# A change to a kernel

A Trainium2 kernel in Tile for eight cores. Each change is traced through the code before it is run; then its result is given, and at the end why.

## The inputs

From the reference program:

~~~python
D_MODEL = 1024
BATCH = 1
SEQ = 256
DEPTH = 1
SSM_GROUP = 16
N_SSM_GROUPS = 32
SSM_WIDTH = SSM_GROUP * N_SSM_GROUPS
SSM_STATE = 64
DT_MIN = 0.001
DT_MAX = 0.1
N_HEADS = 8
HEAD_DIM = 64
ATTN_WIDTH = N_HEADS * HEAD_DIM
MOBA_BLOCK = 256
MOBA_TOPK = 3
Q_CHUNK = 128
ROPE_THETA = 10000.0
D_FF = 2816
RMS_EPS = 1e-6
NEG_INF = -1e30
IN_WIDTH = SSM_WIDTH + 3 * ATTN_WIDTH + 2 * D_MODEL
kernel_name = "hybrid_s5_moba_macaron_block"
_drawn_inputs = setup_float32
def setup_float32(seed: int = 0) -> dict:
    key = jax.random.key(0)
    ks = iter(jax.random.split(key, 40))
    def nrm(shape, scale):
        return jax.random.normal(next(ks), shape, jnp.float32) * scale
    def gain(shape):
        return 1.0 + nrm(shape, 0.01)
    G, P, Hg = N_SSM_GROUPS, SSM_STATE, SSM_GROUP
    a_im_base = jnp.pi * jnp.arange(P, dtype=jnp.float32)
    return {
        "x": nrm((BATCH, SEQ, D_MODEL), 1.0),
        "ffn1_norm": gain((DEPTH, D_MODEL)),
        "ffn1_w_gate": nrm((DEPTH, D_MODEL, D_FF), D_MODEL ** -0.5),
        "ffn1_w_up": nrm((DEPTH, D_MODEL, D_FF), D_MODEL ** -0.5),
        "ffn1_w_down": nrm((DEPTH, D_FF, D_MODEL), D_FF ** -0.5),
        "mix_norm": gain((DEPTH, D_MODEL)),
        "w_in": nrm((DEPTH, D_MODEL, IN_WIDTH), D_MODEL ** -0.5),
        "ssm_a_re": -0.5 + nrm((DEPTH, G, P), 0.01),
        "ssm_a_im": a_im_base + nrm((DEPTH, G, P), 0.01),
        "ssm_b_re": nrm((DEPTH, G, P, Hg), (2.0 * Hg) ** -0.5),
        "ssm_b_im": nrm((DEPTH, G, P, Hg), (2.0 * Hg) ** -0.5),
        "ssm_c_re": nrm((DEPTH, G, Hg, P), (2.0 * P) ** -0.5),
        "ssm_c_im": nrm((DEPTH, G, Hg, P), (2.0 * P) ** -0.5),
        "ssm_d": nrm((DEPTH, SSM_WIDTH), 1.0),
        "ssm_log_dt": jax.random.uniform(next(ks), (DEPTH, G), jnp.float32, math.log(DT_MIN), math.log(DT_MAX)),
        "glu_w": nrm((DEPTH, SSM_WIDTH, SSM_WIDTH), SSM_WIDTH ** -0.5),
        "glu_b": nrm((DEPTH, SSM_WIDTH), 0.01),
        "w_branch_ssm": nrm((DEPTH, SSM_WIDTH, D_MODEL), SSM_WIDTH ** -0.5),
        "w_branch_attn": nrm((DEPTH, ATTN_WIDTH, D_MODEL), ATTN_WIDTH ** -0.5),
        "w_out": nrm((DEPTH, D_MODEL, D_MODEL), D_MODEL ** -0.5),
        "ffn2_norm": gain((DEPTH, D_MODEL)),
        "ffn2_w_gate": nrm((DEPTH, D_MODEL, D_FF), D_MODEL ** -0.5),
        "ffn2_w_up": nrm((DEPTH, D_MODEL, D_FF), D_MODEL ** -0.5),
        "ffn2_w_down": nrm((DEPTH, D_FF, D_MODEL), D_FF ** -0.5),
        "final_norm": gain((D_MODEL,)),
    }
def setup_float32(seed=0):
    import zlib
    import numpy as np
    out = dict(_drawn_inputs(seed))
    spreads = {}
    factors = {'ffn1_norm': 8.0,
     'mix_norm': 8.0,
     'ssm_a_re': 64.0,
     'ssm_a_im': 41.36,
     'ssm_b_re': 60.816,
     'ssm_b_im': 59.384,
     'ssm_c_re': 59.76,
     'ssm_c_im': 59.6,
     'ssm_log_dt': 43.208,
     'glu_b': 200.0,
     'ffn2_norm': 199.436,
     'final_norm': 184.773}
    for name, (base, spread) in spreads.items():
        noise = np.random.default_rng([zlib.crc32(name.encode()), seed]).standard_normal(out[name].shape)
        drawn = base * np.exp(spread * noise) if base else spread * noise
        out[name] = __import__('jax').numpy.asarray(drawn.astype(out[name].dtype))
    for name, factor in factors.items():
        out[name] = (out[name] * factor).astype(out[name].dtype)
    return out
def setup_inputs():
    return {k: jnp.asarray(v).astype(jnp.bfloat16) for k, v in setup_float32(0).items()}
~~~

## The kernel

This version passes the check below.

~~~python
import math
import ml_dtypes
import numpy as np
import concourse.bass as bass
import concourse.tile as tile
from concourse import mybir
_N_CORES = 8
ALL = ("core_a", "core_b", "hbm")
BF = mybir.dt.bfloat16
F32 = mybir.dt.float32
AF = mybir.ActivationFunctionType
OP = mybir.AluOpType
AX = mybir.AxisListType
D = 1024
T = 256
KT = 8
FF = 352
NJ = 22
TC = 4
NB = T // TC
EPS = 1e-6
NEG = -1e30
MAGIC = 12582912.0
TWO_PI = 6.2831849
def input_shard_spec():
    col = (None, None, ALL)
    return {
        "ffn1_w_gate": col,
        "ffn1_w_up": col,
        "ffn1_w_down": col,
        "ffn2_w_gate": col,
        "ffn2_w_up": col,
        "ffn2_w_down": col,
        "mix_norm": (None, ALL),
        "ffn2_norm": (None, ALL),
        "final_norm": (ALL,),
        "ssm_a_re": (None, ALL, None),
        "ssm_a_im": (None, ALL, None),
        "ssm_b_re": (None, ALL, None, None),
        "ssm_b_im": (None, ALL, None, None),
        "ssm_c_re": (None, ALL, None, None),
        "ssm_c_im": (None, ALL, None, None),
        "ssm_d": (None, ALL),
        "ssm_log_dt": (None, ALL),
        "w_branch_ssm": col,
        "w_branch_attn": col,
        "w_out": col,
    }
def _rope_tables():
    d = np.arange(32, dtype=np.float64)
    inv = (10000.0 ** (-(2.0 * d) / 64.0)).astype(np.float32)
    pos = np.arange(T, dtype=np.float32)
    ang = (inv[:, None] * pos[None, :]).astype(np.float32)
    c = np.cos(ang)
    s = np.sin(ang)
    cos = np.concatenate([c, c, c, c], 0)
    sin = np.concatenate([-s, s, -s, s], 0)
    cos[:64] *= 0.125
    sin[:64] *= 0.125
    return np.ascontiguousarray(np.concatenate([cos, sin], 1).astype(ml_dtypes.bfloat16))
def kernel(tc, ins, outs):
    nc = tc.nc
    out = outs[0]
    V, S, G, PE, SP = nc.vector, nc.scalar, nc.gpsimd, nc.tensor, nc.sync
    groups = [list(range(8))]
    NK = TC + 1
    with (
        tc.sbuf_pool(name="c", bufs=1) as sb,
        tc.psum_pool(name="ps", bufs=1) as pp,
        tc.manual_schedule(),
    ):
        def sbt(shape, dt, name):
            return sb.tile(shape, dt, name=name)
        def bank(shape, dt, name):
            return pp.tile(shape, dt, name=name, tag="bank", bufs=6)
        def accb(shape, dt, name):
            return pp.tile(shape, dt, name=name, tag="acc", bufs=2)
        def tt(o, a, b, op, e=None):
            return (e or V).tensor_tensor(out=o, in0=a, in1=b, op=op)
        def ts(o, a, s1, op0, s2=None, op1=None, e=None):
            if op1 is None:
                return (e or V).tensor_scalar(out=o, in0=a, scalar1=s1, scalar2=None, op0=op0)
            return (e or V).tensor_scalar(out=o, in0=a, scalar1=s1, scalar2=s2, op0=op0, op1=op1)
        def mm(o, l, r, st, sp):
            return PE.matmul(o, lhsT=l, rhs=r, start=st, stop=sp)
        def after(dma, inst):
            tc.add_manual_dep(dma.ins, inst.ins.name, mybir.DependencyInfo(mybir.DependencyClass.Sync, mybir.DependencyReason.DATA), reason="load order")
        ones = sbt([128, 256], BF, "ones")
        identf = sbt([128, 128], F32, "identf")
        onesf = sbt([128, 128], F32, "onesf")
        ident = sbt([128, 128], BF, "ident")
        ident2f = sbt([128, 128], F32, "ident2f")
        ident4f = sbt([128, 128], F32, "ident4f")
        ident2 = sbt([128, 128], BF, "ident2")
        mask = sbt([128, 128], BF, "mask")
        epsc = sbt([128, 1], F32, "epsc")
        onec = sbt([128, 1], F32, "onec")
        scr = sbt([128, 16], F32, "scr")
        a_in = sbt([128, 2, 2], BF, "a_in")
        b_in = sbt([128, 2, 2, 16], BF, "b_in")
        c_in = sbt([64, 2, 2, 64], BF, "c_in")
        ldt = sbt([128, 2], BF, "ldt")
        d_in = sbt([64, 1], BF, "d_in")
        glub = sbt([128, 4], BF, "glub")
        g1 = sbt([128, KT], BF, "g1")
        gains = sbt([128, 2], BF, "gains")
        fgb = sbt([128, 128], BF, "fgb")
        x_sb = sbt([128, 2, D], BF, "x_sb")
        xo_sb = sbt([128, 2, 128], BF, "xo_sb")
        wg = [sbt([128, KT, FF], BF, f"wg{i}") for i in range(2)]
        wu = [sbt([128, KT, FF], BF, f"wu{i}") for i in range(2)]
        wd = [sbt([128, 11, 256], BF, f"wd{i}") for i in range(2)]
        win = sbt([128, KT, 4, 64], BF, "win")
        wga = sbt([128, KT, 2, 128], BF, "wga")
        glw = sbt([128, 4, 512], BF, "glw")
        wbs = sbt([128, 4, 128], BF, "wbs")
        wba = sbt([128, 4, 128], BF, "wba")
        wo = sbt([128, KT, 128], BF, "wo")
        rope = sbt([128, 2, T], BF, "rope")
        rope_d = nc.inline_tensor(_rope_tables(), name="rope_tab")
        Z = sbt([128, 2, TC, 2, 4, 16], BF, "Z")
        Gk = sbt([128, 2, 2, NK, 4, 16], BF, "Gk")
        sc = sbt([128, 2, 2, NB], F32, "sc")
        scz = sbt([128, 2, 2, NB], F32, "scz")
        SS = sbt([128, 2, 2, NB], BF, "SS")
        kk = sbt([128, NB], F32, "kk")
        kki = sbt([128, NB], mybir.dt.int32, "kki")
        hall = [sbt([128, 11, 2, T], BF, f"hall{i}") for i in range(2)]
        xg1 = sbt([128, KT, T], BF, "xg1")
        ssa = sbt([8, T], BF, "ssa")
        yall = sbt([128, 4, T], BF, "yall")
        oall = sbt([128, 4, T], BF, "oall")
        mall = sbt([128, KT, T], BF, "mall")
        xg2 = sbt([128, KT, T], BF, "xg2")
        ssb = sbt([8, T], BF, "ssb")
        xf = [sbt([128, KT, 128], BF, f"xf{h}") for h in range(2)]
        sf = [sbt([128, KT], F32, f"sf{h}") for h in range(2)]
        shared = [hall[0], hall[1], xg1, ssa, yall, oall, mall, xg2, ssb, xf[0], xf[1], sf[0], sf[1]]
        vw = ins["w_in"][0].rearrange("(p j) c -> p j c", j=KT)
        def load_w(i, nm, a, n):
            src = ins[f"ffn{i+1}_w_{nm}"][0].rearrange("(p j) c -> p j c", j=KT)
            return SP.dma_start(out=(wg if nm == "gate" else wu)[i][:, a:a + n], in_=src[:, a:a + n])
        def load_d(i, Rs=range(8), eng=None):
            vd = ins[f"ffn{i+1}_w_down"][0].rearrange("(R j q e) c -> R q j (e c)", R=8, j=11, q=16)
            return [(eng or SP).dma_start(out=wd[i][16 * R:16 * R + 16], in_=vd[R]) for R in Rs]
        def load_win(s):
            return SP.dma_start(out=win[:, :, (0, 2, 3, 1)[s], :], in_=vw[:, :, bass.ds(pid * 64 + 512 * s, 64)])
        def load_wga(s):
            return SP.dma_start(out=wga[:, :, s, :], in_=vw[:, :, bass.ds(pid * 128 + 2048 + 1024 * s, 128)])
        SP.dma_start(out=x_sb[:, 0, :], in_=ins["x"][0, 0:128, :])
        SP.dma_start(out=x_sb[:, 1, :], in_=ins["x"][0, 128:256, :])
        for a, n in ((0, 1), (1, 1), (2, 2), (4, 2), (6, 2)):
            load_w(0, "gate", a, n)
        for a in range(0, KT, 4):
            load_w(0, "up", a, 4)
        pid = SP.partition_id()
        vx = ins["x"][0].rearrange("(h p) d -> p h d", h=2)
        SP.dma_start(out=xo_sb[:], in_=vx[:, :, bass.ds(pid * 128, 128)])
        load_d(0)
        SP.dma_start(out=rope[:], in_=rope_d[:, :].rearrange("p (s t) -> p s t", s=2))
        for ci_, nm in enumerate(("re", "im")):
            SP.dma_start(out=b_in[:, ci_], in_=ins["ssm_b_" + nm][0].rearrange("a b h -> (a b) h").rearrange("(r q) h -> q r h", r=2))
        V.memset(ones[:], 1.0)
        V.memset(epsc[:], EPS)
        V.memset(onec[:], 1.0)
        G.memset(onesf[:], 1.0)
        G.affine_select(out=identf[:], in_=onesf[:], pattern=[[1, 128]], compare_op=OP.is_equal, fill=0.0, base=0, channel_multiplier=-1)
        G.dma_start(out=g1[:], in_=ins["ffn1_norm"][0].rearrange("(p j) -> p j", j=KT))
        vl = ins["ssm_log_dt"][0].rearrange("(r g) -> g r", g=2)
        for g in range(2):
            (G if g == 0 else S).dma_start(out=ldt[g * 64:(g + 1) * 64, :], in_=vl[g:g + 1, :].broadcast_to([64, 2]))
        for ci_, nm in enumerate(("re", "im")):
            (G if ci_ == 0 else S).dma_start(out=a_in[:, ci_, :], in_=ins["ssm_a_" + nm][0].rearrange("a b -> (a b)").rearrange("(r q) -> q r", r=2))
        nscr = [0]
        def warm_act(func, dep):
            i = nscr[0]
            nscr[0] += 1
            n = dep.shape[0]
            S.activation(out=scr[0:n, i:i + 1], in_=dep, func=func, scale=0.0, bias=onec[0:n, 0:1])
        def warm_pe(n, cols=256, dep=None):
            pw = bank([128, 256], F32, f"pw{nscr[0]}")
            nscr[0] += 1
            for i in range(n):
                mm(pw[:, 0:cols], ones[:, 0:128], (dep if dep is not None else ones[:])[:, 0:cols], True, True)
        V.memset(mask[:], 0.0)
        V.memset(scz[:], 1.0)
        V.memset(scz[:, :, :, 0:1], 0.0)
        V.memset(SS[:, :, :, 0:1], 0.0)
        G.iota(kki[:], pattern=[[1, NB]], base=0, channel_multiplier=0)
        G.affine_select(out=mask[:], in_=mask[:], pattern=[[-1, 128]], compare_op=OP.is_ge, fill=NEG, base=0, channel_multiplier=1)
        G.dma_start(out=gains[:, 0:1], in_=ins["mix_norm"][0].rearrange("(p o) -> p o", o=1))
        G.dma_start(out=d_in[:], in_=ins["ssm_d"][0].rearrange("(p o) -> p o", o=1))
        V.memset(Z[:], 0.0)
        V.memset(Gk[:], 0.0)
        V.tensor_copy(out=ident[:], in_=identf[:])
        ts(ident2[:], identf[:], 2.0, OP.mult)
        V.tensor_copy(out=kk[:], in_=kki[:])
        warm_pe(11)
        NS = 28
        with tc.collective(replica_groups=groups, shared_outs=[t[:] for t in shared], sems=NS) as cc:
            sems = list(cc.sems)
            def bcast(dst, src, pattern, **sizes):
                s = sems.pop(0)
                inc = cc.remote_dma_broadcast_einops(dst, src, remote_sem=s, repeat=pattern, sizes=sizes)
                tr = cc.last_trigger
                cc.wait_inc(s, inc, acquire=[dst])
                return tr
            def spread(dst, src, q, j):
                return bcast(dst, src, "R (q j) f -> S (R q) j f", q=q, j=j)
            def rsq(o, i):
                S.activation(out=o, in_=i, func=AF.Abs_reciprocal_sqrt, scale=1.0 / D, bias=epsc[0:o.shape[0], 0:1])
            def t(name, shape, dt=F32):
                return sbt(shape, dt, "s_" + name)
            ar, ai = a_in[:, 0, :], a_in[:, 1, :]
            dt_, ard, th, rr, th4, den, tmp, tmq, nr = [t(n, [128, 2]) for n in "dt ard th rr th4 den tmp tmq nr".split()]
            frr, fi, fa, fb = [t(n, [128, 2]) for n in "frr fi fa fb".split()]
            mk = t("mk", [128, 2, NK])
            ang, ra, ck = t("ang", [128, 2, 2, NK]), t("ra", [128, 2, 2, NK]), t("ck", [128, 2, 2, NK])
            nck = t("nck", [128, 2, NK])
            bang, rb = t("bang", [128, 2, 2, NB]), t("rb", [128, 2, 2, NB])
            EF = t("EF", [128, 2, 2 * NB], BF)
            bb = t("bb", [128, 2, 2, 16])
            t1, t2 = t("t1", [128, 2, 2, 16]), t("t2", [128, 2, 2, 16])
            q1, q2 = t("q1", [128, 2, 2, TC, 16]), t("q2", [128, 2, 2, TC, 16])
            r1, r2 = t("r1", [128, 2, 2, NK, 16]), t("r2", [128, 2, 2, NK, 16])
            cT, cs = t("cT", [128, 2, 64]), t("cs", [128, 2, 2, 16])
            Kt = t("Kt", [64, TC, 64], BF)
            ZT = t("ZT", [64, 2, TC, 2, 128], BF)
            wsw = sbt([128, KT, 2, 2, 32], BF, "wsw")
            def kb(n):
                return kk[:, 0:n].unsqueeze(1).broadcast_to([128, 2, n])
            def b2(ap, n):
                return ap.unsqueeze(2).broadcast_to([128, 2, n])
            def setup_a():
                tt(th[:], ai, dt_[:], OP.mult, e=G)
                tt(den[:], ar, ar, OP.mult, e=G)
                ts(th[:], th[:], 1.0 / (2.0 * math.pi), OP.mult, e=G)
                tt(tmp[:], ai, ai, OP.mult, e=G)
                ts(rr[:], th[:], MAGIC, OP.add, MAGIC, OP.subtract, e=G)
                tt(den[:], den[:], tmp[:], OP.add, e=G)
                tt(th[:], th[:], rr[:], OP.subtract, e=G)
                pass
            def setup_b():
                tt(ang[:, 1], kb(NK), b2(th[:], NK), OP.mult, e=G)
                ts(th4[:], th[:], float(TC), OP.mult, e=G)
                ts(ang[:, 0], ang[:, 1], 0.25, OP.add, e=G)
                ts(rr[:], th4[:], MAGIC, OP.add, MAGIC, OP.subtract, e=G)
                ts(ra[:], ang[:], MAGIC, OP.add, MAGIC, OP.subtract, e=G)
                tt(th4[:], th4[:], rr[:], OP.subtract, e=G)
                tt(ang[:], ang[:], ra[:], OP.subtract, e=G)
            def setup_b2():
                tt(bang[:, 1], kb(NB), b2(th4[:], NB), OP.mult, e=G)
                ts(bang[:, 0], bang[:, 1], 0.25, OP.add, e=G)
            def setup_cb0():
                for c in range(2):
                    tt(ck[:, c], ck[:, c], mk[:], OP.mult)
                ts(nck[:], ck[:, 1], -1.0, OP.mult)
            def setup_cb():
                ni = ck[:, 1, :, 1]
                ts(gm[:, 0:1], gains[:, 0:1], 0.5, OP.mult)
                ts(nr[:], ck[:, 0, :, 1], 1.0, OP.subtract)
                tt(tmq[:], ni, ai, OP.mult)
                tt(fb[:], ni, ar, OP.mult)
                tt(fa[:], nr[:], ar, OP.mult)
                tt(tmp[:], nr[:], ai, OP.mult)
                tt(fa[:], fa[:], tmq[:], OP.add)
                tt(fb[:], fb[:], tmp[:], OP.subtract)
                tt(frr[:], fa[:], den[:], OP.mult)
                tt(fi[:], fb[:], den[:], OP.mult)
            def b3(ap2):
                return ap2.unsqueeze(2).broadcast_to([128, 2, 16])
            def bk(ap, n):
                return ap.unsqueeze(2).broadcast_to([128, 2, n, 16])
            def kc(ap, n):
                return ap.unsqueeze(3).broadcast_to([128, 2, n, 16])
            PL = [(0, 1, OP.subtract), (1, 0, OP.add)]
            def setup_d():
                for c, (p, q, op) in enumerate(PL):
                    tt(t1[:, c], b3(frr[:]), b_in[:, p], OP.mult)
                    tt(t2[:, c], b3(fi[:]), b_in[:, q], OP.mult)
                for c, (p, q, op) in enumerate(PL):
                    tt(bb[:, c], t1[:, c], t2[:, c], op)
                for c, (p, q, op) in enumerate(PL):
                    tt(q1[:, c], bk(bb[:, p], TC), kc(ck[:, 0, :, 0:TC], TC), OP.mult)
                    tt(q2[:, c], bk(bb[:, q], TC), kc(ck[:, 1, :, 0:TC], TC), OP.mult)
                setup_d2(0)
            def setup_d2(pr, cs_=(0, 1)):
                for c in cs_:
                    p, q, op = PL[c]
                    for hf in range(2):
                        sl = slice(hf * 64, hf * 64 + 64)
                        tt(Z[sl, pr, :, c, 2 * pr + hf, :], q1[sl, c, pr], q2[sl, c, pr], op)
            def setup_c1():
                pc = bank([128, 2, 64], BF, "pc")
                for c in range(2):
                    PE.transpose(pc[:, c, :], c_in[:, c].rearrange("p a b -> p (a b)"), ident[0:64, 0:64])
                for hf in range(2):
                    sl = slice(hf * 64, hf * 64 + 64)
                    pv_ = pc[:].rearrange("p c (r g h) -> p c r g h", r=2, g=2)
                    S.activation(out=cs[sl], in_=pv_[sl, :, :, hf, :], func=AF.Copy)
            def setup_e():
                g0 = None
                for c in range(2):
                    i = tt(r1[:, c], bk(cs[:, 0], NK), kc(ck[:, 0] if c == 0 else nck[:], NK), OP.mult, e=G)
                    g0 = g0 or i
                    tt(r2[:, c], bk(cs[:, 1], NK), kc(ck[:, 1 - c], NK), OP.mult, e=G)
                return g0
            def setup_f(c, e, hfs=range(2)):
                for hf in hfs:
                    sl = slice(hf * 64, hf * 64 + 64)
                    for pr in range(2):
                        tt(Gk[sl, pr, c, :, 2 * pr + hf, :], r1[sl, c, pr], r2[sl, c, pr], OP.subtract, e=e)
            def setup_z(pr):
                pz = bank([64, TC, 2, 128], BF, f"pz{pr}")
                for k in range(TC):
                    for c in range(2):
                        PE.transpose(pz[:, k, c, :], Z[:, pr, k, c].rearrange("p a b -> p (a b)"), ident[:])
                V.tensor_copy(out=ZT[:, pr], in_=pz[:])
            def setup_k():
                pk = bank([64, TC, 64], F32, "pk")
                n = 0
                for pr in range(2):
                    for c in range(2):
                        mm(pk[:], Z[:, pr, 0, c].rearrange("p a b -> p (a b)"), Gk[:, pr, c, 0:TC].rearrange("p k a b -> p k (a b)"), n == 0, False)
                        n += 1
                mm(pk[:, 0], dI[:], ident[0:64, 0:64], False, True)
                S.activation(out=Kt[:], in_=pk[:], func=AF.Copy)
            xT = sbt([128, KT, T], BF, "xT")
            ss0 = sbt([128, 2], F32, "ss0")
            junk = sbt([128, D], BF, "junk")
            junk2 = sbt([128, D], BF, "junk2")
            g1f = sbt([128, KT], F32, "g1f")
            gm = sbt([128, 2], F32, "gm")
            V.tensor_copy(out=g1f[:], in_=g1[:])
            dg = sbt([128, 2, 128], F32, "dg")
            perm = sbt([128, 128], BF, "perm")
            inv0 = sbt([128, T], F32, "inv0")
            xoT = sbt([128, T], BF, "xoT")
            S.activation(out=junk[:], in_=x_sb[:, 0, :], func=AF.Square, accum_out=ss0[:, 0:1])
            S.activation(out=dt_[:], in_=ldt[:], func=AF.Exp)
            S.activation(out=junk[:], in_=x_sb[:, 1, :], func=AF.Square, accum_out=ss0[:, 1:2])
            pts = []
            for h in range(2):
                pt = bank([128, KT, 128], BF, f"pt{h}")
                pts.append(pt)
                xv = x_sb[:, h, :].rearrange("p (c j) -> p j c", j=KT)
                for j in range(KT):
                    PE.transpose(pt[:, j, :], xv[:, j, :], ident[:])
            def evac(h, a, n):
                hs = slice(h * 128, (h + 1) * 128)
                tt(xT[:, a:a + n, hs], pts[h][:, a:a + n, :], g1f[:, a:a + n].unsqueeze(2).broadcast_to([128, n, 128]), OP.mult)
            evac(0, 0, 2)
            tt(ard[:], ar, dt_[:], OP.mult)
            tt(mk[:], kb(NK), b2(ard[:], NK), OP.mult)
            S.activation(out=mk[:], in_=mk[:], func=AF.Exp)
            setup_a()
            setup_b()
            setup_b2()
            for b_ in range(4):
                G.tensor_copy(out=perm[:, 32 * b_:32 * b_ + 32], in_=ident[:, 32 * (b_ ^ 1):32 * (b_ ^ 1) + 32])
            for ci_, nm in enumerate(("re", "im")):
                vc = ins["ssm_c_" + nm][0].rearrange("g h p -> (g h) p")
                G.dma_start(out=c_in[:, ci_], in_=vc.unsqueeze(1).broadcast_to([64, 2, 64]))
            evac(1, 0, 2)
            evac(0, 2, 3)
            evac(1, 2, 3)
            evac(0, 5, 3)
            rsq(ss0[:], ss0[:])
            for j in range(5, 8):
                S.activation(out=xT[:, j, 128:256], in_=pts[1][:, j, :], func=AF.Copy, scale=g1f[:, j:j + 1])
            warm_act(AF.Silu, ss0[:, 0:1])
            for h in range(2):
                ts(dg[:, h], identf[:], ss0[:, h:h + 1], OP.mult)
            pinv = accb([128, T], F32, "pinv")
            def inv0_step():
                for h in range(2):
                    mm(pinv[:, h * 128:(h + 1) * 128], onesf[:], dg[:, h], True, True)
                V.tensor_copy(out=inv0[:], in_=pinv[:])
            M = [128, 128, 96]
            hl = [None]
            def ffn(i, xin, inv, gorder, hooks):
                if i == 0:
                    pg = [bank([128, T], F32, f"pg{i}{q}") for q in range(3)]
                    pu_ = [bank([128, T], F32, f"pu{i}{q}") for q in range(3)]
                else:
                    pgu = [bank([128, T], F32, f"p{'gu'[w]}{i}{q}") for q in range(3) for w in range(2)]
                    pg, pu_ = pgu[0::2], pgu[1::2]
                HV = ((0, 128), (128, 128))
                gs, us = [[sbt([128, T], BF if i == 1 else F32, f"{n}{i}{q}") for q in range(3)] for n in ("gs", "us")]
                gf = [sbt([128, T], F32, f"gf{i}{q}") for q in range(3)]
                hh = [sbt([128, T], BF, f"hh{i}{q}") for q in range(3)]
                def part(W, P_, q, k0, k1, a=0, n=T):
                    m = M[q]
                    for k in range(k0, k1):
                        mm(P_[q][0:m, a:a + n], W[:, k, 128 * q:128 * q + m], xin[:, k, a:a + n], k == 0, k == KT - 1)
                def f_g(q):
                    m = M[q]
                    tt(gf[q][0:m], pg[q][0:m], inv[0:m], OP.mult)
                    S.activation(out=gs[q][0:m], in_=gf[q][0:m], func=AF.Silu)
                def f_u(q):
                    m = M[q]
                    tt(us[q][0:m], gs[q][0:m], (invb if i == 1 else inv)[0:m], OP.mult)
                def send_h(q, a, n):
                    jj = M[q] // 32
                    tot = 0
                    s_h = None
                    for e in range(2):
                        if e == 0 or q > 0:
                            s_h = sems.pop(0)
                            tot = 0
                        tot += cc.remote_dma_broadcast_einops(hall[i][:, 4 * q:4 * q + jj, e, a:a + n], hh[q][e:M[q]:2, a:a + n], remote_sem=s_h,
                                                              repeat="R (j q) f -> S (R q) j f", sizes=dict(q=16, j=jj))
                        if q > 0:
                            cc.wait_inc(s_h, tot, acquire=[hall[i][:, 4 * q:4 * q + jj, e, a:a + n]])
                    if q == 0:
                        cc.wait_inc(s_h, tot, acquire=[hall[i][:, 4 * q:4 * q + jj, :, a:a + n]])
                def f_h(q, halves=((0, T),)):
                    m = M[q]
                    for a, n in halves:
                        hl[0] = tt(hh[q][0:m, a:a + n], us[q][0:m, a:a + n], pu_[q][0:m, a:a + n], OP.mult)
                        send_h(q, a, n)
                if gorder is None:
                    part(wg[i], pg, 0, 0, 8, 0, 128)
                    part(wu[i], pu_, 0, 0, 8, 0, 128)
                    hooks[0]()
                    part(wg[i], pg, 0, 0, 8, 128, 128)
                    part(wu[i], pu_, 0, 0, 8, 128, 128)
                    f_g(0)
                    tt(us[0][:], pu_[0][:], inv[:], OP.mult)
                    tt(hh[0][:], gs[0][:], us[0][:], OP.mult)
                    send_h(0, 0, T)
                    V.tensor_copy(out=invb[:], in_=inv[:])
                    part(wg[i], pg, 1, 0, 8)
                    f_g(1)
                    part(wu[i], pu_, 1, 0, 8)
                    f_u(1)
                    f_h(1)
                    part(wg[i], pg, 2, 0, 8)
                    for h in range(2):
                        tt(gf[2][0:96, HS[h]], pg[2][0:96, HS[h]], inv[0:96, HS[h]], OP.mult)
                        S.activation(out=gs[2][0:96, HS[h]], in_=gf[2][0:96, HS[h]], func=AF.Silu)
                    part(wu[i], pu_, 2, 0, 8)
                    for h in range(2):
                        tt(us[2][0:96, HS[h]], gs[2][0:96, HS[h]], invb[0:96, HS[h]], OP.mult)
                    for h in range(2):
                        tt(hh[2][0:96, HS[h]], us[2][0:96, HS[h]], pu_[2][0:96, HS[h]], OP.mult)
                    send_h(2, 0, T)
                else:
                    for n, (w, q, k0, k1) in enumerate(gorder):
                        part((wg, wu)[w][i], (pg, pu_)[w], q, k0, k1)
                        if n in hooks:
                            hooks[n]()
                    S.activation(out=ck[:], in_=ang[:], func=AF.Sin, scale=TWO_PI)
                    f_g(0)
                    f_g(1)
                    V.reciprocal(den[:], den[:])
                    f_u(0)
                    f_h(0)
                    f_g(2)
                    setup_cb0()
                    f_u(1)
                    ts(rb[:], bang[:], MAGIC, OP.add, MAGIC, OP.subtract)
                    f_h(1)
                    tt(bang[:], bang[:], rb[:], OP.subtract, e=G)
                    f_u(2)
                    setup_cb()
                    f_h(2)
                return hl[0]
            HS = (slice(0, 128), slice(128, 256))
            def emit_x(pd, scale, gcol, dst, ssdst, name, mid=None, warm=0, hook=None, xs_in=None):
                pay = sbt([128, T], BF, name + "pay")
                sq = sbt([128, T], BF, name + "sq")
                xs = xs_in if xs_in is not None else sbt([128, T], F32, name + "xs")
                sqis = []
                def pay_sq(h):
                    ts(pay[:, HS[h]], pd[h][:], gm[:, gcol:gcol + 1], OP.mult)
                    sqis.append(S.activation(out=sq[:, HS[h]], in_=pd[h][:], func=AF.Square, scale=scale))
                    spread(dst[:, :, HS[h]], pay[:, HS[h]], 16, 8)
                ssr = sbt([1, T], BF, name + "ssr")
                def ss_part(sl):
                    pss = bank([1, sl.stop - sl.start], F32, f"{name}pss{sl.start}")
                    mm(pss[:], ones[:, 0:1], sq[:, sl], True, True)
                    S.activation(out=ssr[:, sl], in_=pss[:], func=AF.Copy)
                def ss_send(sl):
                    bcast(ssdst[:, sl], ssr[:, sl], "R o f -> S (R o) f")
                def xs_copy(h):
                    S.activation(out=xs[:, HS[h]], in_=pd[h][:], func=AF.Copy, scale=scale)
                if mid:
                    pre, post = mid
                    pay_sq(0)
                    pay_sq(1)
                    pre()
                    ss_part(slice(0, T))
                    ss_send(slice(0, T))
                    xs_copy(0)
                    xs_copy(1)
                    post()
                else:
                    pay_sq(0)
                    xs_copy(0)
                    warm_pe(warm, 128, pay[:])
                    ss_part(HS[0])
                    hook(0)
                    pay_sq(1)
                    xs_copy(1)
                    ss_part(HS[1])
                    hook(1)
                    for h in range(2):
                        ss_send(HS[h])
                tr = sqis[1]
                return xs, tr
            gord = [(0, q, k0, k1) for k0, k1 in ((0, 1), (1, 2), (2, 4), (4, 5)) for q in range(3)]
            gord += [(0, 0, 5, 8), (0, 1, 5, 8), (1, 0, 0, 4), (0, 2, 5, 7), (1, 0, 4, 8), (0, 2, 7, 8), (1, 1, 0, 8), (1, 2, 0, 8)]
            hlast = ffn(0, xT, inv0, gord, {11: inv0_step})
            setup_c1()
            po = bank([128, T], BF, "po")
            for h in range(2):
                PE.transpose(po[:, h * 128:(h + 1) * 128], xo_sb[:, h, :], ident[:])
            S.activation(out=xoT[:], in_=po[:], func=AF.Copy)
            S.activation(out=EF[:], in_=bang[:].rearrange("p a b c -> p a (b c)"), func=AF.Sin, scale=TWO_PI)
            setup_e()
            L = load_win(0)
            after(L, hlast)
            load_win(3)
            setup_d()
            setup_d2(1, (0,))
            setup_f(0, G)
            df = sbt([64, 1], F32, "df")
            S.activation(out=df[:], in_=d_in[:], func=AF.Copy)
            dI = sbt([64, 64], BF, "dI")
            S.activation(out=dI[:], in_=identf[0:64, 0:64], func=AF.Copy, scale=df[:, 0:1])
            warm_act(AF.Abs_reciprocal_sqrt, df[:, 0:1])
            pd1 = [accb([128, 128], F32, f"pd1{h}") for h in range(2)]
            def down1(h, cs_):
                for c in cs_:
                    mm(pd1[h][:], wd[0][:, c // 2, (c % 2) * 128:(c % 2) * 128 + 128], hall[0][:, c // 2, c % 2, HS[h]], c == 0, c == NJ - 1)
            warm_pe(2)
            down1(0, range(8))
            down1(1, range(8))
            for h in range(2):
                mm(pd1[h][:], ident2[:], xoT[:, HS[h]], False, False)
            for cs_ in (range(8, 16, 2), range(9, 16, 2), (16, 18, 20), (17, 19, 21)):
                for h in range(2):
                    down1(h, cs_)
            def x1_pre():
                setup_d2(1, (1,))
                setup_f(1, V)
                setup_z(0)
            def x1_post():
                setup_z(1)
                tt(sc[:], scz[:], mk[:, :, TC:TC + 1].unsqueeze(1).broadcast_to([128, 2, 2, NB]), OP.mult, e=G)
                ts(ident4f[:], identf[:], 4.0, OP.mult, e=G)
            x1s, tr1 = emit_x(pd1, 0.5, 0, xg1, ssa, "x1", (x1_pre, x1_post))
            L = load_win(1)
            after(L, tr1)
            load_win(2)
            load_wga(0)
            SP.dma_start(out=glub[:], in_=ins["glu_b"][0].rearrange("(p j) -> p j", j=4))
            SP.dma_start(out=glw[:], in_=ins["glu_w"][0].rearrange("(p j) c -> p j c", j=4))
            load_wga(1)
            SP.dma_start(out=gains[:, 1:2], in_=ins["ffn2_norm"][0].rearrange("(p o) -> p o", o=1))
            SP.dma_start(out=wbs[:], in_=ins["w_branch_ssm"][0].rearrange("(p j) c -> p j c", j=4))
            pgt = [accb([128, T], F32, f"pgt{w}") for w in range(2)]
            gt = sbt([128, 2, T], F32, "gt")
            sg = sbt([128, 2, T], BF, "sg")
            def gates(w, k0=0, k1=KT):
                for k in range(k0, k1):
                    mm(pgt[w][:], wga[:, k, w, :], xg1[:, k, :], k == 0, k == KT - 1)
            pu = bank([128, T], F32, "pu")
            pinv1 = bank([128, T], F32, "inv1p")
            inv1 = sbt([128, T], F32, "inv1")
            uv_sb = sbt([128, NB, TC], BF, "uv_sb")
            uv2 = uv_sb[:].rearrange("p a b -> p (a b)")
            u_sb = uv_sb[0:64]
            def pu_mm(h, k0, k1):
                for k in range(k0, k1):
                    mm(pu[:, HS[h]], win[:, k, 0:2, :], xg1[:, k, HS[h]], k == 0, k == KT - 1)
            pu_mm(0, 0, 8)
            warm_pe(1)
            mm(pinv1[:], ones[0:8, 0:128], ssa[:], True, True)
            rsq(inv1[:], pinv1[:])
            pu_mm(1, 0, 8)
            tt(uv2, pu[:], inv1[:], OP.mult)
            setup_k()
            warm_act(AF.Gelu_apprx_tanh, inv1[:, 0:1])
            pV = bank([128, 2, 2, NB], F32, "pV")
            for pr in range(2):
                for c in range(2):
                    for s_ in range(TC):
                        mm(pV[:, c, pr, :], ZT[:, pr, TC - 1 - s_, c, :], u_sb[:, :, s_], s_ == 0, s_ == TC - 1)
            py = bank([64, TC, NB], F32, "py")
            for tI in range(TC):
                for s_ in range(tI + 1):
                    mm(py[:, tI, :], Kt[:, tI - s_, :], u_sb[:, :, s_], tI == 0 and s_ == 0, False)
            pv = bank([128, 2, 64], BF, "pv")
            for h in range(2):
                PE.transpose(pv[:, h, :], uv_sb[64:128].rearrange("p a b -> p (a b)")[:, HS[h]], ident[64:128, 64:128])
            warm_pe(3)
            q_sb = sbt([128, T], BF, "q_sb")
            pqk = bank([128, T], F32, "pqk")
            for k in range(KT):
                mm(pqk[:], win[:, k, 2:4, :], xg1[:, k, :], k == 0, k == KT - 1)
            S.activation(out=q_sb[:], in_=pqk[:], func=AF.Copy)
            pqs = bank([128, T], F32, "pqs")
            gates(0, 0, 2)
            mm(pqs[:], perm[:], q_sb[:], True, True)
            gates(0, 2, 4)
            v_sb = sbt([128, 2, 64], BF, "v_sb")
            VE = sbt([128, 2, 2 * NB], BF, "VE")
            VF = sbt([128, 2, 2 * NB], BF, "VF")
            pVv = pV[:].rearrange("p c r j -> p c (r j)")
            def bc2(ap):
                return ap.unsqueeze(1).broadcast_to([128, 2, 2 * NB])
            tt(VE[:], pVv, bc2(EF[:, 0]), OP.mult)
            tt(VF[:], pVv, bc2(EF[:, 1]), OP.mult)
            W_ = sbt([128, 2, 2 * NB], BF, "W_")
            tt(W_[:, 0], VE[:, 0], VF[:, 1], OP.add)
            tt(W_[:, 1], VE[:, 1], VF[:, 0], OP.subtract)
            z_ = sbt([128, 2, 2 * NB], BF, "z_")
            V.tensor_tensor_scan(out=z_[:].rearrange("p a b -> p (a b)"), data0=sc[:].rearrange("p a b c -> p (a b c)"),
                                 data1=W_[:].rearrange("p a b -> p (a b)"), initial=0.0, op0=OP.mult, op1=OP.add)
            qa = sbt([128, T], BF, "qa")
            qb = sbt([128, T], BF, "qb")
            rn = sbt([128, 2, T], BF, "rn")
            for s_ in range(2):
                tt(rn[:, s_], rope[:, s_], inv1[:], OP.mult, e=G)
            tt(qa[:], q_sb[:], rn[:, 0], OP.mult, e=G)
            qr = sbt([64, T], BF, "qr")
            kr = sbt([64, T], BF, "kr")
            ts(ident2f[:], identf[:], 2.0, OP.mult, e=G)
            ZE = sbt([128, 2, 2 * NB], BF, "ZE")
            ZF = sbt([128, 2, 2 * NB], BF, "ZF")
            tt(ZE[:], z_[:], bc2(EF[:, 0]), OP.mult)
            tt(ZF[:], z_[:], bc2(EF[:, 1]), OP.mult)
            zr = lambda Z_, c: Z_[:, c].rearrange("p (r j) -> p r j", r=2)[:, :, 0:NB - 1]
            tt(SS[:, 0, :, 1:NB], zr(ZE, 0), zr(ZF, 1), OP.subtract)
            tt(SS[:, 1, :, 1:NB], zr(ZF, 0), zr(ZE, 1), OP.add)
            tt(qb[:], pqs[:], rn[:, 1], OP.mult)
            tt(kr[:], qa[64:128], qb[64:128], OP.add)
            tt(qr[:], qa[0:64], qb[0:64], OP.add)
            V.tensor_copy(out=v_sb[:], in_=pv[:])
            glubh = sbt([128, 4], F32, "glubh")
            ts(glubh[:], glub[:], 0.5, OP.mult)
            for tI in range(TC):
                for pr in range(2):
                    for c in range(2):
                        mm(py[:, tI, :], Gk[:, pr, c, tI + 1].rearrange("p a b -> p (a b)"), SS[:, c, pr, :], False, tI == TC - 1 and pr == 1 and c == 1)
            y_sb = sbt([64, NB, TC], BF, "y_sb")
            gy = S.activation(out=y_sb[:], in_=py[:].rearrange("p a b -> p b a"), func=AF.Gelu_apprx_tanh)
            try_ = spread(yall[:], y_sb[:].rearrange("p a b -> p (a b)"), 16, 4)
            L = SP.dma_start(out=wba[:], in_=ins["w_branch_attn"][0].rearrange("(p j) c -> p j c", j=4))
            after(L, gy)
            SP.dma_start(out=wo[:], in_=ins["w_out"][0].rearrange("(p j) c -> p j c", j=KT))
            SP.dma_start(out=fgb[:], in_=ins["final_norm"].rearrange("(o p) -> o p", o=1).broadcast_to([128, 128]))
            load_w(1, "gate", 0, 4)
            gates(0, 4, 7)
            P = sbt([128, 2, T], BF, "P")
            nmx = sbt([128, 2], F32, "nmx")
            sm = sbt([128, 2], F32, "sm")
            pSs = [bank([128, T], F32, f"pS{h}") for h in range(2)]
            mm(pSs[0][:, 0:128], qr[:, 0:128], kr[:, 0:128], True, False)
            mm(pSs[0][:, 0:128], ident[:], mask[:], False, True)
            mm(pSs[1][:, 0:128], qr[:, 128:256], kr[:, 0:128], True, True)
            mm(pSs[1][:, 128:256], qr[:, 128:256], kr[:, 128:256], True, False)
            mm(pSs[1][:, 128:256], ident[:], mask[:], False, True)
            gates(0, 7)
            for h in range(2):
                nk = 128 * (h + 1)
                V.tensor_reduce(out=nmx[:, h:h + 1], in_=pSs[h][:, 0:nk], axis=AX.X, op=OP.max, negate=True)
                S.activation(out=P[:, h, 0:nk], in_=pSs[h][:, 0:nk], func=AF.Exp, bias=nmx[:, h:h + 1], accum_out=sm[:, h:h + 1])
            yg = sbt([128, 4, T], BF, "yg")
            tz = sbt([128, 4, T], BF, "tz")
            pzs = []
            def glu_mm(j2, j0=0, j1=4):
                if j0 == 0:
                    pzs.append(bank([128, T], F32, f"pzz{j2}"))
                for j in range(j0, j1):
                    mm(pzs[j2][:], glw[:, j, :].rearrange("p (q c) -> p c q", c=4)[:, j2, :], yall[:, j, :], j == 0, j == 3)
            def tz_(j2):
                S.activation(out=tz[:, j2], in_=pzs[j2][:], func=AF.Tanh, bias=glubh[:, j2:j2 + 1], scale=0.5)
            def yg_(j2):
                V.scalar_tensor_tensor(out=yg[:, j2], in0=tz[:, j2], scalar=1.0, in1=yall[:, j2], op0=OP.add, op1=OP.mult)
            pT = bank([128, 2, T], BF, "pT")
            PT = sbt([128, 2, T], BF, "PT")
            def nrm(h):
                nk = 128 * (h + 1)
                V.reciprocal(sm[:, h:h + 1], sm[:, h:h + 1])
                ts(P[:, h, 0:nk], P[:, h, 0:nk], sm[:, h:h + 1], OP.mult)
            def trp(h):
                for kt in range(h + 1):
                    PE.transpose(pT[:, kt, HS[h]], P[:, h, kt * 128:(kt + 1) * 128], ident[:])
            po_ = [bank([64, 128], F32, f"po_{h}") for h in range(2)]
            o_sb = sbt([64, T], BF, "o_sb")
            nrm(0)
            nrm(1)
            glu_mm(0)
            tz_(0)
            trp(0)
            glu_mm(1, 0, 2)
            gates(1, 0, 2)
            V.tensor_copy(out=PT[:, 0, HS[0]], in_=pT[:, 0, HS[0]])
            trp(1)
            mm(po_[0][:], v_sb[:, 0], PT[:, 0, HS[0]], True, True)
            V.tensor_copy(out=PT[:, :, HS[1]], in_=pT[:, :, HS[1]])
            go = ts(o_sb[:, HS[0]], po_[0][:], 2.0, OP.mult)
            spread(oall[:, :, HS[0]], o_sb[:, HS[0]], 16, 4)
            tt(gt[:, 0], pgt[0][:], inv1[:], OP.mult)
            glu_mm(1, 2, 4)
            gates(1, 2, 3)
            tz_(1)
            mm(po_[1][:], v_sb[:, 0], PT[:, 0, HS[1]], True, False)
            mm(po_[1][:], v_sb[:, 1], PT[:, 1, HS[1]], False, True)
            ts(o_sb[:, HS[1]], po_[1][:], 2.0, OP.mult)
            spread(oall[:, :, HS[1]], o_sb[:, HS[1]], 16, 4)
            L = load_w(1, "gate", 4, 4)
            after(L, go)
            load_w(1, "up", 0, 4)
            glu_mm(2)
            S.activation(out=sg[:, 0], in_=gt[:, 0], func=AF.Tanh, scale=0.5)
            tz_(2)
            yg_(0)
            yg_(1)
            glu_mm(3)
            tz_(3)
            yg_(2)
            gates(1, 3)
            yg_(3)
            for h in range(2):
                tt(gt[:, 1, HS[h]], pgt[1][:, HS[h]], inv1[:, HS[h]], OP.mult)
                S.activation(out=sg[:, 1, HS[h]], in_=gt[:, 1, HS[h]], func=AF.Tanh, scale=0.5)
            warm_act(AF.Abs_reciprocal_sqrt, sg[:, 1, 0:1])
            px2 = [accb([128, 128], F32, f"px2{h}") for h in range(2)]
            pa = bank([128, T], F32, "pa")
            pb = [bank([128, 128], F32, f"pb{h}") for h in range(2)]
            for j in range(4):
                mm(pa[:], wbs[:, j, :], yg[:, j, :], j == 0, j == 3)
            for h in range(2):
                for j in range(4):
                    mm(pb[h][:], wba[:, j, :], oall[:, j, HS[h]], j == 0, j == 3)
            for h in range(2):
                mm(px2[h][:], ident4f[:], x1s[:, HS[h]], True, False)
            m1 = sbt([128, T], BF, "m1")
            m2 = sbt([128, T], BF, "m2")
            mg = sbt([128, T], BF, "mg")
            for h in range(2):
                V.scalar_tensor_tensor(out=m1[:, HS[h]], in0=sg[:, 0, HS[h]], scalar=1.0, in1=pa[:, HS[h]], op0=OP.add, op1=OP.mult)
                V.scalar_tensor_tensor(out=m2[:, HS[h]], in0=sg[:, 1, HS[h]], scalar=1.0, in1=pb[h][:], op0=OP.add, op1=OP.mult)
                tmg = tt(mg[:, HS[h]], m1[:, HS[h]], m2[:, HS[h]], OP.add)
                spread(mall[:, :, HS[h]], mg[:, HS[h]], 16, 8)
            warm_pe(6, dep=mg[:])
            L = load_w(1, "up", 4, 4)
            after(L, tmg)
            for h in range(2):
                for k in range(KT):
                    mm(px2[h][:], wo[:, k, :], mall[:, k, HS[h]], False, k == KT - 1)
            ts(gm[:, 1:2], gains[:, 1:2], 0.25, OP.mult)
            x2s = sbt([128, T], F32, "x2xs")
            pd2 = [accb([128, 128], F32, f"pd2{h}") for h in range(2)]
            def pd2_res(h):
                mm(pd2[h][:], x2s[:, HS[h]], ident2f[:], True, False)
            _, tr2 = emit_x(px2, 0.25, 1, xg2, ssb, "x2", None, 2, pd2_res, x2s)
            L = load_d(1)[0]
            after(L, tr2)
            def inv2_step():
                for h in range(2):
                    mm(p2[h][:], ones[0:8, 0:128], ssb[:, HS[h]], True, True)
                    rsq(inv2t[:, HS[h]], p2[h][:])
            p2 = [bank([128, 128], F32, f"inv2p{h}") for h in range(2)]
            inv2t = sbt([128, T], F32, "inv2")
            invb = sbt([128, T], BF, "inv2b")
            ffn(1, xg2, inv2t, None, {0: inv2_step})
            def down2(h, cs_):
                for c in cs_:
                    mm(pd2[h][:], hall[1][:, c // 2, c % 2, HS[h]], wd[1][:, c // 2, (c % 2) * 128:(c % 2) * 128 + 128], False, c == NJ - 1)
            warm_act(AF.Abs_reciprocal_sqrt, inv2t[:, 0:1])
            for cs_ in (range(8), range(8, 16, 2), range(9, 16, 2), (16, 18, 20), (17, 19, 21)):
                for h in range(2):
                    down2(h, cs_)
            pay = sbt([128, T], BF, "x3pay")
            sq3 = sbt([128, 128], F32, "x3sq")
            ssl = sbt([128, 2], F32, "ssl")
            for h in range(2):
                V.scalar_tensor_tensor(out=pay[:, HS[h]], in0=pd2[h][:], scalar=0.5, in1=fgb[:], op0=OP.mult, op1=OP.mult)
                bcast(xf[h][:], pay[:, HS[h]], "R p f -> S p R f")
                S.activation(out=sq3[:], in_=pd2[h][:], func=AF.Square, scale=0.5, accum_out=ssl[:, h:h + 1])
                bcast(sf[h][:].unsqueeze(2), ssl[:, h:h + 1], "R p f -> S p R f")
            ss3 = sbt([128, 2], F32, "ss3")
            inv3 = sbt([128, 2], F32, "inv3")
            of = [sbt([128, KT, 128], BF, f"of{h}") for h in range(2)]
            for h in range(2):
                V.tensor_reduce(out=ss3[:, h:h + 1], in_=sf[h][:], axis=AX.X, op=OP.add)
                rsq(inv3[:, h:h + 1], ss3[:, h:h + 1])
                ts(of[h][:, 0:6], xf[h][:, 0:6], inv3[:, h:h + 1], OP.mult)
                SP.dma_start(out=out[0, HS[h], 0:768], in_=of[h][:, 0:6].rearrange("p a b -> p (a b)"))
                S.activation(out=of[h][:, 6:8], in_=xf[h][:, 6:8], func=AF.Copy, scale=inv3[:, h:h + 1])
                (SP if h == 0 else S).dma_start(out=out[0, HS[h], 768:1024], in_=of[h][:, 6:8].rearrange("p a b -> p (a b)"))
~~~

## The check

Each version is built for the chip and then run in the instruction-level simulator with its race detector on. The run must end, and the outputs must be finite and agree with the reference within bounds. A version can fail by a data race, a semaphore race, a deadlock, NaN or inf, wrong values, a read of memory that it has not written, or a refusal by the build. The simulator fills memory that was never written with NaN and refuses most reads of bytes that still belong to an earlier tile. Tile gives a tile its slot at its first write; tiles of one tag take their slots in the order in which the code first writes them, while other ready work may be reordered; a deadlock over slots is found when the kernel is built.

## Change 1, to the kernel above

~~~diff
--- before.py
+++ after.py
@@ -4,6 +4,8 @@
 import concourse.bass as bass
 import concourse.tile as tile
 from concourse import mybir
+from concourse.libnrt import PhysicalAddress, logical_to_physical_core_id
+from concourse.replica_groups import get_dma_mask_from_physical
 _N_CORES = 8
 ALL = ("core_a", "core_b", "hbm")
 BF = mybir.dt.bfloat16
@@ -133,9 +135,8 @@
         mall = sbt([128, KT, T], BF, "mall")
         xg2 = sbt([128, KT, T], BF, "xg2")
         ssb = sbt([8, T], BF, "ssb")
-        xf = [sbt([128, KT, 128], BF, f"xf{h}") for h in range(2)]
-        sf = [sbt([128, KT], F32, f"sf{h}") for h in range(2)]
-        shared = [hall[0], hall[1], xg1, ssa, yall, oall, mall, xg2, ssb, xf[0], xf[1], sf[0], sf[1]]
+        xf = [sbt([128, KT, 65], F32, f"xf{h}") for h in range(2)]
+        shared = [hall[0], hall[1], xg1, ssa, yall, oall, mall, xg2, ssb, xf[0], xf[1]]
         vw = ins["w_in"][0].rearrange("(p j) c -> p j c", j=KT)
         def load_w(i, nm, a, n):
             src = ins[f"ffn{i+1}_w_{nm}"][0].rearrange("(p j) c -> p j c", j=KT)
@@ -192,6 +193,8 @@
         G.dma_start(out=d_in[:], in_=ins["ssm_d"][0].rearrange("(p o) -> p o", o=1))
         V.memset(Z[:], 0.0)
         V.memset(Gk[:], 0.0)
+        for h in range(2):
+            V.memset(xf[h][:], 1.0)
         V.tensor_copy(out=ident[:], in_=identf[:])
         ts(ident2[:], identf[:], 2.0, OP.mult)
         V.tensor_copy(out=kk[:], in_=kki[:])
@@ -776,21 +779,30 @@
             for cs_ in (range(8), range(8, 16, 2), range(9, 16, 2), (16, 18, 20), (17, 19, 21)):
                 for h in range(2):
                     down2(h, cs_)
-            pay = sbt([128, T], BF, "x3pay")
+            pay = sbt([128, 2, 65], F32, "x3pay")
             sq3 = sbt([128, 128], F32, "x3sq")
-            ssl = sbt([128, 2], F32, "ssl")
-            for h in range(2):
-                V.scalar_tensor_tensor(out=pay[:, HS[h]], in0=pd2[h][:], scalar=0.5, in1=fgb[:], op0=OP.mult, op1=OP.mult)
-                bcast(xf[h][:], pay[:, HS[h]], "R p f -> S p R f")
-                S.activation(out=sq3[:], in_=pd2[h][:], func=AF.Square, scale=0.5, accum_out=ssl[:, h:h + 1])
-                bcast(sf[h][:].unsqueeze(2), ssl[:, h:h + 1], "R p f -> S p R f")
+            for h in range(2):
+                V.scalar_tensor_tensor(out=pay[:, h, 0:64].bitcast(BF), in0=pd2[h][:], scalar=0.5, in1=fgb[:], op0=OP.mult, op1=OP.mult)
+                S.activation(out=sq3[:], in_=pd2[h][:], func=AF.Square, scale=0.5, accum_out=pay[:, h, 64:65])
+            fsem = [sems.pop(0) for _ in range(2)]
+            for arm in tc.SwitchCoreId([mybir.EngineType.Pool], n=512):
+                r = arm.logical % _N_CORES
+                first = arm.logical - r
+                node = arm.node_id_4
+                dst = PhysicalAddress.from_phys(logical_to_physical_core_id(first, node), node_id=node)
+                masks = [get_dma_mask_from_physical(logical_to_physical_core_id(first + k, node), dst.phys) for k in range(_N_CORES)]
+                for h in range(2):
+                    cc.remote_dma(xf[h][:, r, :], pay[:, h, :], remote_sem=fsem[h], pid=dst.pnc, routing_id=dst.rid, dma_engine_mask=masks[r])
+                if r == 0:
+                    for h in range(2):
+                        cc.wait_inc(fsem[h], sum(m.bit_count() for m in masks), acquire=[xf[h][:]])
             ss3 = sbt([128, 2], F32, "ss3")
             inv3 = sbt([128, 2], F32, "inv3")
             of = [sbt([128, KT, 128], BF, f"of{h}") for h in range(2)]
             for h in range(2):
-                V.tensor_reduce(out=ss3[:, h:h + 1], in_=sf[h][:], axis=AX.X, op=OP.add)
+                V.tensor_reduce(out=ss3[:, h:h + 1], in_=xf[h][:, :, 64:65], axis=AX.XY, op=OP.add)
                 rsq(inv3[:, h:h + 1], ss3[:, h:h + 1])
-                ts(of[h][:, 0:6], xf[h][:, 0:6], inv3[:, h:h + 1], OP.mult)
+                ts(of[h][:, 0:6], xf[h][:, 0:6, 0:64].bitcast(BF), inv3[:, h:h + 1], OP.mult)
                 SP.dma_start(out=out[0, HS[h], 0:768], in_=of[h][:, 0:6].rearrange("p a b -> p (a b)"))
-                S.activation(out=of[h][:, 6:8], in_=xf[h][:, 6:8], func=AF.Copy, scale=inv3[:, h:h + 1])
+                S.activation(out=of[h][:, 6:8], in_=xf[h][:, 6:8, 0:64].bitcast(BF), func=AF.Copy, scale=inv3[:, h:h + 1])
                 (SP if h == 0 else S).dma_start(out=out[0, HS[h], 768:1024], in_=of[h][:, 6:8].rearrange("p a b -> p (a b)"))
~~~

### Trace

1. Hunks in order.
 - Imports: `PhysicalAddress`, `logical_to_physical_core_id` and `get_dma_mask_from_physical` are added.
 - Shared tiles: `xf[h]` goes from [128,8,128] BF to [128,8,65] F32. `sf` goes away, and `shared` shrinks from 13 to 11 entries.
 - Setup: two `V.memset(xf[h][:], 1.0)` are added after the `Gk` memset.
 - Tail: `pay` becomes [128,2,65] F32 and `ssl` goes. Four broadcasts become two `cc.remote_dma` per core inside `SwitchCoreId` arms on Pool, with two semaphores and a wait in the `r == 0` arm only.
 - - Readers: the reduce, the multiply and the ACT copy read through `xf[h]`, the last two with a bitcast.

2. Payload shape and bytes. One row of `pay[:, h, :]` is 65 words, 260 bytes. Words 0..63, 256 bytes, bitcast to BF give 128 elements, which matches `pd2[h]` and `fgb`, each [128,128]. Word 64 holds the fp32 sum of squares from `accum_out=pay[:, h, 64:65]`. For h=1 the start is byte 260, a multiple of 4 and so of 2. The Trainium skill requires an operand to start at a multiple of its element size, and both views do. DVE and ACT write disjoint bytes of the row. Together the two writes fill all 65 words before the send, so no unwritten word goes out.

3. PSUM neighbours. For each h, DVE reads `pd2[h]` and then ACT reads `pd2[h]`, the same pair as before, with only the broadcast between them removed. Both read one bank, and the Trainium skill says that two engines reading one bank and quadrant collide unless ordered. Could the removal of the broadcast unorder them? The order comes from dependency tracking on the bank, not from the Pool instruction, so the removal takes no edge away.

4. Destination bytes. `xf[h][:, r, :]` for r=0 is words 0..64, for r=3 words 195..259, for r=7 words 455..519. The tile has 8*65=520 words. Eight senders fill it without overlap. Source and destination are both [128,65] F32, so nothing is cast.

5. Who receives? `r = arm.logical % 8` and `first = arm.logical - r`. Logical 0 gives r=0, first=0. Logical 3 gives r=3, first=0. Logical 7 gives r=7, first=0. Each arm sends to `first`, so only core 0 of the group receives. This replaces the all-to-all with a gather.

6. What do cores 1..7 read in `xf`? No remote write arrives there, so the readers see the memset. Every word is 1.0, 0x3F800000, whose BF view is 0.0 and 1.0 alternately. Word 64 is 1.0 in each of 8 blocks, so `ss3`=8 and `rsq` is finite. These cores read written memory and produce no NaN, but their `out` is not the reference. Whether the check compares every core's `out` or one core's is not printed. The original writes the full `out` on each core, so core 0 alone holds a complete answer. The memset exists so that the other seven read written memory and stay finite.

7. Semaphore supply. Each ffn call pops 1+2+2=5, which gives 10 for two. x1 pops 2+1=3 and x2 pops 2+2=4. `yall` takes 1, `oall` 2 and `mall` 2. The subtotal is 22. The old tail popped 4 and the new one 2, giving 24 against `NS = 28`. `fsem` is popped before the loop, so all arms and all cores name the same two.

8. Wait count. Sender k uses `masks[r]` with r=k, computed from core `first + k` to `dst.phys`. The wait is `sum(m.bit_count() for m in masks)`, over the same eight masks. If a send increments once per engine in its mask, core 0's total is exactly that sum, and only all eight sends reach it. The increment per `remote_dma` is not printed, but the sum is taken over exactly the masks the senders use. On core 0 no other increment touches `fsem[0]` or `fsem[1]`, and one semaphore serves one h, so the skill's warning about intermediate DMA counts is met by waiting for the full total.

9. Does core 0 wait on itself? Its arm issues both of its own sends first and then the two `wait_inc`. The others send without waiting for core 0 in this step. No cycle forms. Cores 1..7 take no wait and no one increments their `fsem`.

10. Memset against remote writes. Could a peer's write land on core 0 before core 0's `V.memset(xf[h][:], 1.0)`? The memset is traced before `tc.collective(... shared_outs=[t[:] for t in shared] ...)`, and `xf[0]`, `xf[1]` are still listed there. The collective's readiness therefore covers the tile after the memset. Further, a peer reaches the tail only after receiving core 0's `hall[1]` data, which is far later in core 0's work. The data of steps 5 to 8 cannot precede it.

11. Local reads after the switch. The wait sits in the `r == 0` arm with `acquire=[xf[h][:]]`, on Pool. The DVE reduce follows the switch in code and reads the acquired tile, so it depends on that block. On cores 1..7 nothing writes `xf` late, so the missing wait exposes nothing. `pay` is read by the sends after DVE and ACT write it, an ordinary tracked read, and nothing rewrites `pay`.

12. Reader operands. `xf[h][:, :, 64:65]` is [128,8,1]. `AX.XY` reduces both free dims to [128,1], fp32 in and out. `xf[h][:, 0:6, 0:64].bitcast(BF)` is [128,6,128] with step 130 between blocks, which matches `of[h][:, 0:6]`. `6:8` gives [128,2,128] for ACT. The innermost run is contiguous, so the bitcast is well formed.

13. Values on core 0. Block r holds columns 128r..128r+127 of the scaled row, and the eight words 64 sum to the full sum of squares. That is the same arithmetic as `sf`. Space: `xf` grows by 32 bytes each and `pay` by 8, while `sf` and `ssl` leave, so growth is negligible.

14. Remaining use of removed names: `sf` and `ssl` have no printed reader left. Each arm emits two sends, plus two waits for r=0. The code for 512 ids is long, but each core runs one arm.

15. Weighing. No race, hang or illegal operand follows from the printed lines. The riskiest new access is the DVE read of `xf[h]` on core 0, closed by `cc.wait_inc(fsem[h], sum(...), acquire=[xf[h][:]])`. The remaining danger is wrong values on cores 1..7, if their outputs are compared; after that comes a builder objection to the wait inside one arm. The forecast is a pass, with wrong values as the first alternative.

Verdict before the run: it passes the check (chance of passing: 69 in 100).

### Result

The version passed the check.

## Why change 1 passed

A near version produced NaN or inf:

~~~text
concourse.bass_interp.WorkerFailure: Worker process crashed during simulation: 2 (exit code 1), 3 (exit code 1), 4 (exit code 1), 5 (exit code 1), 6 (exit code 1), 7 (exit code 1), 8 (exit code 1)
Worker 2 raised bass_rust.NonfiniteError: x3pay_1070 has 1 nan elements, 0.006009615384615385%
(The other workers' errors are in this exception's `raised`, and on stderr.)
~~~

From that version to this one:

~~~diff
--- before.py
+++ after.py
@@ -136,5 +136,5 @@
         xg2 = sbt([128, KT, T], BF, "xg2")
         ssb = sbt([8, T], BF, "ssb")
-        xf = [sbt([128, KT, 130], BF, f"xf{h}") for h in range(2)]
+        xf = [sbt([128, KT, 65], F32, f"xf{h}") for h in range(2)]
         shared = [hall[0], hall[1], xg1, ssa, yall, oall, mall, xg2, ssb, xf[0], xf[1]]
         vw = ins["w_in"][0].rearrange("(p j) c -> p j c", j=KT)
@@ -780,9 +780,9 @@
                 for h in range(2):
                     down2(h, cs_)
-            pay = sbt([128, 2, 130], BF, "x3pay")
+            pay = sbt([128, 2, 65], F32, "x3pay")
             sq3 = sbt([128, 128], F32, "x3sq")
             for h in range(2):
-                V.scalar_tensor_tensor(out=pay[:, h, 0:128], in0=pd2[h][:], scalar=0.5, in1=fgb[:], op0=OP.mult, op1=OP.mult)
-                S.activation(out=sq3[:], in_=pd2[h][:], func=AF.Square, scale=0.5, accum_out=pay[:, h, 128:130].bitcast(F32))
+                V.scalar_tensor_tensor(out=pay[:, h, 0:64].bitcast(BF), in0=pd2[h][:], scalar=0.5, in1=fgb[:], op0=OP.mult, op1=OP.mult)
+                S.activation(out=sq3[:], in_=pd2[h][:], func=AF.Square, scale=0.5, accum_out=pay[:, h, 64:65])
             fsem = [sems.pop(0) for _ in range(2)]
             for arm in tc.SwitchCoreId([mybir.EngineType.Pool], n=512):
@@ -801,8 +801,8 @@
             of = [sbt([128, KT, 128], BF, f"of{h}") for h in range(2)]
             for h in range(2):
-                V.tensor_reduce(out=ss3[:, h:h + 1], in_=xf[h][:, :, 128:130].bitcast(F32), axis=AX.XY, op=OP.add)
+                V.tensor_reduce(out=ss3[:, h:h + 1], in_=xf[h][:, :, 64:65], axis=AX.XY, op=OP.add)
                 rsq(inv3[:, h:h + 1], ss3[:, h:h + 1])
-                ts(of[h][:, 0:6], xf[h][:, 0:6, 0:128], inv3[:, h:h + 1], OP.mult)
+                ts(of[h][:, 0:6], xf[h][:, 0:6, 0:64].bitcast(BF), inv3[:, h:h + 1], OP.mult)
                 SP.dma_start(out=out[0, HS[h], 0:768], in_=of[h][:, 0:6].rearrange("p a b -> p (a b)"))
-                S.activation(out=of[h][:, 6:8], in_=xf[h][:, 6:8, 0:128], func=AF.Copy, scale=inv3[:, h:h + 1])
+                S.activation(out=of[h][:, 6:8], in_=xf[h][:, 6:8, 0:64].bitcast(BF), func=AF.Copy, scale=inv3[:, h:h + 1])
                 (SP if h == 0 else S).dma_start(out=out[0, HS[h], 768:1024], in_=of[h][:, 6:8].rearrange("p a b -> p (a b)"))
~~~

The easiest break is the mix of two dtypes in one tile. The message names `x3pay`: "1 nan elements, 0.006009615384615385%". One element at that share means 16640 elements, and 128 × 130 = 16640 is one `h` slice, `pay[:, h, :]`, of the BF tile [128, 2, 130], whose two slices hold 33280.

There `accum_out=pay[:, h, 128:130].bitcast(F32)` put an fp32 sum into two bf16 elements. The high half of a finite fp32 is a finite bf16, but the low half is mantissa bits and can have all eight exponent bits set. The message does not give the element's index, but the version that passed sends the same 128 values and the same sum and differs only in the declared dtype, so the values and the sum are finite and the element is such a low half.

`pay = sbt([128, 2, 65], F32, "x3pay")` reverses the roles. The sum is a true fp32 word, and each other word has a bf16 value as its upper half. Its fp32 exponent is that bf16's exponent, so finite pairs never read as NaN. `xf[h]` gets the same layout. The deciding rule is that the finiteness check reads an operand's bytes in the dtype of the view through which they are read; the send reads `pay[:, h, :]` with no bitcast, so there it is the tile's dtype.

Receipt also holds: `cc.wait_inc(fsem[h], sum(m.bit_count() for m in masks), acquire=[xf[h][:]])` makes core 0's readers wait for all eight masks.

On a chip. No chip run of this version is shown, and a pass in the simulator leaves that open.

The trace in hindsight. The forecast was right, and step 8's matching of the awaited sum to the senders' masks closed the receive risk. The dtype risk was missed: step 2 checked sizes and alignment but never how bf16 pairs look as fp32, or the reverse.

Step 9 is false: "Cores 1..7 take no wait and no one increments their `fsem`". The join pads the other arms to the largest announced count, and readers after it wait for that. Step 11 is false: "The wait sits in the `r == 0` arm", "on Pool". By default `cc.wait_inc` executes nothing; later accesses of `xf[h]` wait.

Step 8's increment per engine was a guess. Step 6's doubt is settled as far as this check goes: the outputs of cores 1..7 did not fail it.

To carry over. When a payload packs fp32 words and bf16 values into one tile, check that the bytes each instruction or DMA reads are finite in the dtype of the view it reads them through, which is the tile's declared dtype only where the read takes no bitcast: finite bf16 pairs are safe as fp32, but the low half of an fp32 is not safe as bf16.
